# A change to a kernel

A Trainium2 kernel in Tile. Each change is traced through the code before it is run; then its result is given, and at the end why.

## The inputs

From the reference program:

~~~python
D_MODEL = 1024
BATCH = 1
SEQ = 256
DEPTH = 2
N_MIXERS = 2
N_A_LAYERS = (DEPTH + 1) // 2
N_B_LAYERS = DEPTH // 2
GLA_HEADS = 4
GLA_DK = (D_MODEL // 2) // GLA_HEADS
GLA_DV = D_MODEL // GLA_HEADS
GLA_GATE_RANK = 16
GLA_GATE_NORM = 16.0
GLA_CHUNK = 64
GLA_QK = GLA_HEADS * GLA_DK
GLA_V = GLA_HEADS * GLA_DV
GLA_IN = 2 * GLA_QK + 2 * GLA_V + 2 * GLA_GATE_RANK
DIFF_HEADS = 8
DIFF_DH = D_MODEL // DIFF_HEADS // 2
DIFF_QK = DIFF_HEADS * 2 * DIFF_DH
DIFF_V = DIFF_HEADS * 2 * DIFF_DH
DIFF_IN = 2 * DIFF_QK + DIFF_V
Q_BLOCK = 128
REL_BUCKETS = 32
REL_MAX_DIST = 128
D_FF = 2816
EPS = 1e-6
kernel_name = "hybrid_gla_diffattn_macaron_encoder"
_drawn_inputs = setup_inputs
def setup_inputs(seed: int = 0) -> dict:
    key = jax.random.key(seed)
    ks = jax.random.split(key, 16)
    f32 = jnp.float32
    nrm = lambda k, shape, s: jax.random.normal(k, shape, f32) * s
    return {
        "x": nrm(ks[0], (BATCH, SEQ, D_MODEL), 1.0),
        "norm_g": 1.0 + nrm(ks[1], (DEPTH, 3, D_MODEL), 0.02),
        "ffn_w_gu": nrm(ks[2], (DEPTH, 2, D_MODEL, 2 * D_FF), D_MODEL ** -0.5),
        "ffn_w_down": nrm(ks[3], (DEPTH, 2, D_FF, D_MODEL), D_FF ** -0.5),
        "gla_w_in": nrm(ks[4], (N_A_LAYERS, D_MODEL, GLA_IN), D_MODEL ** -0.5),
        "gla_w_gate2": nrm(ks[5], (N_A_LAYERS, 2, GLA_GATE_RANK, GLA_QK), GLA_GATE_RANK ** -0.5),
        "gla_b_gate": nrm(ks[6], (N_A_LAYERS, 2, GLA_QK), 0.1),
        "gla_o_norm_g": 1.0 + nrm(ks[7], (N_A_LAYERS, GLA_DV), 0.02),
        "gla_w_out": nrm(ks[8], (N_A_LAYERS, GLA_V, D_MODEL), GLA_V ** -0.5),
        "diff_w_in": nrm(ks[9], (N_B_LAYERS, D_MODEL, DIFF_IN), D_MODEL ** -0.5),
        "diff_qk_norm_g": 1.0 + nrm(ks[10], (N_B_LAYERS, 2, DIFF_DH), 0.02),
        "diff_lambda": nrm(ks[11], (N_B_LAYERS, 4, DIFF_DH), 0.1),
        "diff_subln_g": 1.0 + nrm(ks[12], (N_B_LAYERS, 2 * DIFF_DH), 0.02),
        "diff_w_out": nrm(ks[13], (N_B_LAYERS, DIFF_V, D_MODEL), DIFF_V ** -0.5),
        "rel_bias_table": nrm(ks[14], (REL_BUCKETS, DIFF_HEADS), 0.5),
    }
def setup_inputs(seed=0):
    import zlib
    import numpy as np
    out = dict(_drawn_inputs(seed))
    spreads = {}
    factors = {'gla_o_norm_g': 4.221, 'diff_qk_norm_g': 4.228, 'diff_subln_g': 6.63}
    for name, (base, spread) in spreads.items():
        noise = np.random.default_rng([zlib.crc32(name.encode()), seed]).standard_normal(out[name].shape)
        drawn = base * np.exp(spread * noise) if base else spread * noise
        out[name] = __import__('jax').numpy.asarray(drawn.astype(out[name].dtype))
    for name, factor in factors.items():
        out[name] = (out[name] * factor).astype(out[name].dtype)
    return out
~~~

## The kernel

This version passes the check below.

~~~python
import math
from contextlib import ExitStack
import numpy as np
import concourse.bass as bass
import concourse.tile as tile
from concourse import mybir
from concourse._compat import with_exitstack
F32 = mybir.dt.float32
FR = mybir.dt.float32r
I32 = mybir.dt.int32
AF = mybir.ActivationFunctionType
ALU = mybir.AluOpType
AX = mybir.AxisListType
P = 128
T = 256
D = 1024
KD = D // P
FF = 2816
NFB = FF // P
EPS = 1e-6
GH, DK, DV = 4, 128, 256
DH = 8
LAM_INIT = 0.8 - 0.6 * math.exp(-0.3)
LEVELS = (64, 32, 16, 8, 4, 2, 1)
CW = 256
N_STAGE = 3
N_W = 4
LOOK_DMA = 5
LOOK_SPLIT = 2
def weight_plan(w):
    plan = []
    def cols(a, start, width=CW):
        plan.append((a[:, start : start + width], KD, width))
    def ffn(i, j):
        gu, down = w["ffn_w_gu"][i, j], w["ffn_w_down"][i, j]
        for c in range(FF // CW):
            cols(gu, c * CW)
            cols(gu, FF + c * CW)
        for dc in range(D // CW):
            for k0 in range(0, NFB, KD):
                n = min(KD, NFB - k0)
                plan.append((down[k0 * P : (k0 + n) * P, dc * CW : (dc + 1) * CW], n, CW))
    ffn(0, 0)
    gla = w["gla_w_in"][0]
    cols(gla, gla.shape[1] - P, P)
    for c in (0, 2, 1, 3, 4, 5, 6, 7, 8, 9, 10, 11):
        cols(gla, c * CW)
    for c in range(4):
        cols(w["gla_w_out"][0], c * CW)
    ffn(0, 1)
    ffn(1, 0)
    for c in (0, 4, 1, 5, 2, 6, 3, 7, 8, 9, 10, 11):
        cols(w["diff_w_in"][0], c * CW)
    for c in range(4):
        cols(w["diff_w_out"][0], c * CW)
    ffn(1, 1)
    return plan
@with_exitstack
def trunk(ctx: ExitStack, tc: tile.TileContext, ins, out):
    nc = tc.nc
    mm = nc.tensor.matmul
    const = ctx.enter_context(tc.tile_pool(name="const", bufs=1))
    stage = ctx.enter_context(tc.tile_pool(name="stage", bufs=N_STAGE))
    wpool = ctx.enter_context(tc.tile_pool(name="wpool", bufs=N_W))
    xpool = ctx.enter_context(tc.tile_pool(name="xpool", bufs=1))
    ev = ctx.enter_context(tc.tile_pool(name="ev", bufs=2))
    small = ctx.enter_context(tc.tile_pool(name="small", bufs=2))
    psA = ctx.enter_context(tc.tile_pool(name="psA", bufs=6, space=bass.MemoryType.PSUM))
    psB = ctx.enter_context(tc.tile_pool(name="psB", bufs=2, space=bass.MemoryType.PSUM))
    dram = ctx.enter_context(tc.tile_pool(name="dram", bufs=1, space=bass.MemoryType.DRAM))
    plan = weight_plan(ins)
    staged, split = {}, {}
    state = {"dma": 0, "split": 0, "use": 0}
    def prefetch(n):
        while state["dma"] < min(len(plan), n + LOOK_DMA + 1):
            i = state["dma"]
            src, nk, width = plan[i]
            t = stage.tile([P, KD, CW], F32, tag="stage", name=f"stage{i}")
            nc.sync.dma_start(t[:, :nk, :width], src.rearrange("(k p) n -> p k n", p=P))
            staged[i] = t
            state["dma"] += 1
    def split_weights(n):
        while state["split"] < min(len(plan), n + LOOK_SPLIT + 1):
            i = state["split"]
            _, nk, width = plan[i]
            t = staged.pop(i)
            w = wpool.tile([P, KD, 2, CW], FR, tag="w", name=f"w{i}")
            step = 2 if i < 2 else 4
            for k0 in range(0, nk, step):
                ks = slice(k0, min(k0 + step, nk))
                nc.scalar.activation(w[:, ks, 0, :width], t[:, ks, :width], AF.Copy)
                nc.vector.tensor_tensor(
                    out=w[:, ks, 1, :width], in0=t[:, ks, :width],
                    in1=w[:, ks, 0, :width].bitcast(F32), op=ALU.subtract,
                )
            split[i] = w
            state["split"] += 1
    def next_weights():
        n = state["use"]
        state["use"] += 1
        prefetch(n)
        split_weights(n)
        return split.pop(n)
    def mm1(ps, w, ms, act, k, first, last):
        mm(ps, lhsT=w[:, k, 0, ms], rhs=act[:, k, 0, :], start=first, stop=False)
        mm(ps, lhsT=w[:, k, 0, ms], rhs=act[:, k, 1, :], start=False, stop=False)
        mm(ps, lhsT=w[:, k, 1, ms], rhs=act[:, k, 0, :], start=False, stop=last)
    def project1(w, act, name):
        ps = psA.tile([P, 2, T], F32, tag="A", name=name)
        for b in range(2):
            for k in range(KD):
                mm1(ps[:, b, :], w, slice(b * P, (b + 1) * P), act, k, k == 0, k == KD - 1)
        return ps
    def mm3(ps, w, ms, act, k, first, last, wk=None):
        wk = k if wk is None else wk
        mm(ps, lhsT=w[:, wk, 0, ms], rhs=act[:, k, :, :], start=first, stop=False)
        mm(ps[:, 0:T], lhsT=w[:, wk, 1, ms], rhs=act[:, k, 0, :], start=False, stop=last)
    def project(w, act, name):
        banks = []
        for b in range(2):
            ps = psA.tile([P, 512], F32, tag="A", name=f"{name}_{b}")
            for k in range(KD):
                mm3(ps, w, slice(b * P, (b + 1) * P), act, k, k == 0, k == KD - 1)
            banks.append(ps)
        return banks
    def project_tok(w, act, name):
        ps = psA.tile([P, 2, CW], F32, tag="A", name=name)
        for t in range(2):
            ts_ = slice(t * P, (t + 1) * P)
            for k in range(KD):
                mm(ps[:, t, :], lhsT=act[:, k, 0, ts_], rhs=w[:, k, 0, :], start=k == 0, stop=False)
                mm(ps[:, t, :], lhsT=act[:, k, 0, ts_], rhs=w[:, k, 1, :], start=False, stop=False)
                mm(ps[:, t, :], lhsT=act[:, k, 1, ts_], rhs=w[:, k, 0, :], start=False, stop=k == KD - 1)
        return ps
    def join(banks, out_t):
        h = ev.tile([P, 2, T], F32, tag="half", name="half")
        for b, ps in enumerate(banks):
            nc.scalar.copy(h[:, b, :], ps[:, T:512])
            nc.vector.tensor_tensor(out=out_t[:, b, :], in0=ps[:, 0:T], in1=h[:, b, :], op=ALU.add)
    def rsqrt(v, shape, name):
        y = small.tile(shape, F32, tag=f"rs_y{shape[1]}", name=f"{name}_y")
        t = small.tile(shape, F32, tag=f"rs_t{shape[1]}", name=f"{name}_t")
        nc.vector.tensor_scalar(out=t.bitcast(I32), in0=v.bitcast(I32), scalar1=1, scalar2=None, op0=ALU.logical_shift_right)
        nc.vector.tensor_scalar(out=y.bitcast(I32), in0=t.bitcast(I32), scalar1=-1.0, scalar2=float(0x5F3759DF), op0=ALU.mult, op1=ALU.add)
        for _ in range(3):
            nc.vector.scalar_tensor_tensor(out=t, in0=y, scalar=-0.5, in1=y, op0=ALU.mult, op1=ALU.mult)
            nc.vector.tensor_tensor(out=t, in0=t, in1=v, op=ALU.mult)
            nc.vector.scalar_tensor_tensor(out=y, in0=t, scalar=1.5, in1=y, op0=ALU.add, op1=ALU.mult)
        return y
    cst = const.tile([P, 2 * P + 8], F32, name="cst")
    warm = const.tile([P, 1], F32, name="warm")
    nc.vector.memset(warm, 0.0)
    nc.scalar.activation(warm, warm, AF.Silu)
    nc.scalar.dma_start(cst, ins["c_mats"])
    ident = cst[:, 0:P]
    tri = cst[:, P : 2 * P]
    inv_d, inv_dv, inv_dh2, sel64 = (cst[:, 2 * P + a : 2 * P + b] for a, b in ((0, 1), (1, 2), (2, 3), (4, 6)))
    NG = 48
    rows = const.tile([NG, P], F32, name="rows")
    nc.scalar.dma_start(rows, ins["norm_g"].rearrange("l s (k p) -> (l s k) p", p=P))
    par = const.tile([P, NG], F32, name="par")
    par2 = const.tile([P, 5], F32, name="par2")
    def load_params():
        rows2 = const.tile([5, P], F32, name="rows2")
        nc.sync.dma_start(rows2[0:2, :], ins["gla_o_norm_g"].rearrange("o (k p) -> (o k) p", p=P))
        nc.sync.dma_start(rows2[2:3, :], ins["diff_subln_g"])
        for i in range(2):
            for j in range(2):
                nc.sync.dma_start(rows2[3 + i : 4 + i, j * 64 : (j + 1) * 64], ins["diff_qk_norm_g"][0, i : i + 1, :])
        pst = psB.tile([P, 512], F32, tag="B", name="ps_rows2")
        nc.tensor.transpose(out=pst[:, 0:5], in_=rows2, identity=ident[0:5, 0:5])
        nc.scalar.copy(par2, pst[:, 0:5])
    x = xpool.tile([P, KD, T], F32, tag="x", name="x")
    class Norm:
        def __init__(self, idx):
            self.idx = idx
            self.x2 = xpool.tile([P, KD, 2, T], FR, tag="x2", name=f"x2_{idx}")
            self.acc = ev.tile([P, T], F32, tag="acc", name=f"acc{idx}")
        def block(self, d):
            self.split(d, x[:, d, :])
            self.square(d)
        def split(self, d, src):
            g = par[:, self.idx * KD + d : self.idx * KD + d + 1]
            nc.scalar.activation(self.x2[:, d, 0, :], src, AF.Copy, scale=g)
            nc.vector.scalar_tensor_tensor(
                out=self.x2[:, d, 1, :], in0=src, scalar=g,
                in1=self.x2[:, d, 0, :].bitcast(F32), op0=ALU.mult, op1=ALU.subtract,
            )
        def square(self, d):
            if d == 0:
                nc.scalar.activation(self.acc, x[:, d, :], AF.Square)
            else:
                sq = ev.tile([P, T], F32, tag="sq", name="sq")
                nc.scalar.activation(sq, x[:, d, :], AF.Square)
                nc.vector.tensor_tensor(out=self.acc, in0=self.acc, in1=sq, op=ALU.add)
        def finish(self):
            self.stats()
            self.spread()
        def stats(self):
            ps = psB.tile([P, 512], F32, tag="B", name=f"ps_ms{self.idx}")
            for t in range(2):
                mm(ps[:, t : t + 1], lhsT=self.acc[:, t * P : (t + 1) * P], rhs=inv_d, start=True, stop=True)
            self.var = small.tile([P, 2], F32, tag="var", name=f"var{self.idx}")
            nc.vector.tensor_scalar(out=self.var, in0=ps[:, 0:2], scalar1=EPS, scalar2=None, op0=ALU.add)
            self.r = rsqrt(self.var, [P, 2], f"r{self.idx}")
        def spread(self):
            ps = psB.tile([P, 512], F32, tag="B", name=f"ps_r{self.idx}")
            for t in range(2):
                mm(ps[:, t * P : (t + 1) * P], lhsT=self.r[:, t : t + 1].broadcast_to([P, P]), rhs=ident, start=True, stop=True)
            self.rb = ev.tile([P, 1, T], F32, tag="rb", name=f"rb{self.idx}")
            nc.scalar.copy(self.rb, ps[:, None, 0:T])
            self.rb2 = self.rb.broadcast_to([P, 2, T])
    def down(act, nk, coef, norm):
        for dc in range(D // CW):
            banks = [psA.tile([P, 512], F32, tag="A", name=f"ps_d{dc}_{b}") for b in range(2)]
            for k0 in range(0, nk, KD):
                w = next_weights()
                n = min(KD, nk - k0)
                for b in range(2):
                    for k in range(n):
                        mm3(banks[b], w, slice(b * P, (b + 1) * P), act, k0 + k, k0 + k == 0, k0 + k == nk - 1, wk=k)
            finish_block(banks, dc, coef, norm)
    def finish_block(banks, dc, coef, norm):
        for b, ps in enumerate(banks):
            d = 2 * dc + b
            for h in range(ps.shape[1] // T):
                nc.vector.scalar_tensor_tensor(
                    out=x[:, d, :], in0=ps[:, h * T : (h + 1) * T], scalar=coef,
                    in1=x[:, d, :], op0=ALU.mult, op1=ALU.add,
                )
            if norm is not None:
                norm.block(d)
        if norm is None:
            store(dc)
    def out_proj(act, norm, parts, late):
        held = []
        for dc in range(2):
            banks = [psA.tile([P, T], F32, tag="A", name=f"ps_w{dc}_{b}") for b in range(2)]
            held.append((banks, next_weights()))
        def slices(banks, w, ks):
            for b in range(2):
                for k in ks:
                    mm1(banks[b], w, slice(b * P, (b + 1) * P), act, k, k == 0, k == KD - 1)
        for n, ks in enumerate(parts):
            for dc in range(2):
                slices(*held[dc], ks)
                if n == len(parts) - 1:
                    finish_block(held[dc][0], dc, 1.0, norm)
            if n < len(late):
                late[n]()
        for dc in range(2, 4):
            ps = psA.tile([P, 2, T], F32, tag="A", name=f"ps_w{dc}")
            banks = [ps[:, b, :] for b in range(2)]
            slices(banks, next_weights(), range(KD))
            finish_block(banks, dc, 1.0, norm)
    def store(dc):
        ps = psB.tile([P, 512], F32, tag="B", name=f"ps_o{dc}")
        for t in range(2):
            for b in range(2):
                nc.tensor.transpose(
                    out=ps[:, t * T + b * P : t * T + (b + 1) * P],
                    in_=x[:, 2 * dc + b, t * P : (t + 1) * P], identity=ident,
                )
        o = ev.tile([P, 2, T], F32, tag="half", name="o_tm")
        nc.scalar.copy(o, ps.rearrange("p (t c) -> p t c", t=2))
        nc.sync.dma_start(out[0].rearrange("(t p) c -> p t c", p=P)[:, :, dc * CW : (dc + 1) * CW], o)
    def first_norm():
        n = Norm(0)
        with ExitStack() as xctx:
            xp = xctx.enter_context(tc.tile_pool(name="xin", bufs=1))
            x_tm = xp.tile([P, 2, D], F32, name="x_tm")
            for t in range(2):
                nc.sync.dma_start(x_tm[:, t, :], ins["x"][0, t * P : (t + 1) * P, :])
            prefetch(0)
            pst = psB.tile([P, 512], F32, tag="B", name="ps_rows")
            nc.tensor.transpose(out=pst[:, 0:NG], in_=rows, identity=ident[0:NG, 0:NG])
            nc.scalar.copy(par, pst[:, 0:NG])
            tiles = []
            for kp in range(KD // 2):
                tiles.append(psA.tile([P, 512], F32, tag="A", name=f"ps_x{kp}"))
            for t in range(2):
                for k in range(KD):
                    nc.tensor.transpose(
                        out=tiles[k // 2][:, (k % 2) * T + t * P : (k % 2) * T + (t + 1) * P],
                        in_=x_tm[:, t, k * P : (k + 1) * P], identity=ident,
                    )
            for k in range(KD):
                n.split(k, tiles[k // 2][:, (k % 2) * T : (k % 2 + 1) * T])
            split_weights(0 - LOOK_SPLIT)
            for kp in range(KD // 2):
                nc.vector.tensor_copy(x[:, 2 * kp : 2 * kp + 2, :], tiles[kp].rearrange("p (k t) -> p k t", k=2))
            for k in range(KD):
                n.square(k)
        return n
    def ffn(norm, nxt, first=False):
        with ExitStack() as fctx:
            fp = fctx.enter_context(tc.tile_pool(name="ffn", bufs=2))
            a2 = fp.tile([P, NFB, 2, T], FR, tag="a2", name="a2", bufs=1)
            for c in range(FF // CW):
                if first and c == 3:
                    load_params()
                    relative_bias()
                pg = project(next_weights(), norm.x2, f"ps_g{c}")
                if c == 0:
                    norm.finish()
                gate = fp.tile([P, 2, T], F32, tag="gate", name="gate")
                join(pg, gate)
                nc.vector.tensor_tensor(out=gate, in0=gate, in1=norm.rb2, op=ALU.mult)
                sg = fp.tile([P, 2, T], F32, tag="sg", name="sg")
                nc.scalar.activation(sg, gate, AF.Silu)
                nc.vector.tensor_tensor(out=sg, in0=sg, in1=norm.rb2, op=ALU.mult)
                pu = project(next_weights(), norm.x2, f"ps_u{c}")
                up = fp.tile([P, 2, T], F32, tag="up", name="up")
                join(pu, up)
                nc.vector.tensor_tensor(out=up, in0=up, in1=sg, op=ALU.mult)
                cs = slice(2 * c, 2 * c + 2)
                nc.scalar.activation(a2[:, cs, 0, :], up, AF.Copy)
                nc.vector.tensor_tensor(out=a2[:, cs, 1, :], in0=up, in1=a2[:, cs, 0, :].bitcast(F32), op=ALU.subtract)
            n2 = Norm(nxt) if nxt is not None else None
            down(a2, NFB, 0.5, n2)
        return n2
    def gla(norm, nxt):
        QK = KD // 2
        with ExitStack() as gctx:
            gp = gctx.enter_context(tc.tile_pool(name="gla", bufs=1))
            w2g = gp.tile([P, 2, GH * DK], F32, name="w2g")
            nc.gpsimd.memset(w2g[64:128], 0.0)
            for d in range(2):
                nc.sync.dma_start(w2g[96 + 16 * d : 112 + 16 * d, d, :], ins["gla_w_gate2"][0, d])
                nc.sync.dma_start(w2g[64:65, d, :], ins["gla_b_gate"][0, d : d + 1, :])
            masks = gp.tile([P, len(LEVELS), P], I32, name="masks")
            nc.sync.dma_start(masks, ins["c_masks"])
            qk = gp.tile([P, 2, 8, P], F32, name="qk")
            sd = gp.tile([P, 2, GH, P], F32, name="sd")
            sx = gp.tile([P, 2, GH, P], F32, name="sx")
            v_tm = gp.tile([P, 2, GH * DV], F32, name="v_tm")
            g_tm = gp.tile([P, 2, GH * DV], F32, name="g_tm")
            with tc.tile_pool(name="glb", bufs=2) as lp:
                lr = lp.tile([P, T], F32, tag="lr", name="lr", bufs=1)
                w = next_weights()
                ps = psB.tile([P, 512], F32, tag="B", name="ps_lr")
                for k in range(KD):
                    mm1(ps[:, 0:T], w, slice(0, P), norm.x2, k, k == 0, k == KD - 1)
                norm.stats()
                def qk_block(i):
                    is_k, hp = i % 2, i // 2
                    pq = project1(next_weights(), norm.x2, f"ps_qk{i}")
                    if i == 0:
                        norm.spread()
                    dst = qk[:, is_k, 4 * hp : 4 * hp + 4, :].rearrange("p (h t) c -> p h (t c)", t=2)
                    if is_k:
                        nc.vector.tensor_tensor(out=dst, in0=pq, in1=norm.rb2, op=ALU.mult)
                    else:
                        nc.vector.scalar_tensor_tensor(out=dst, in0=pq, scalar=DK ** -0.5, in1=norm.rb2, op0=ALU.mult, op1=ALU.mult)
                def v_block(c):
                    pv = project_tok(next_weights(), norm.x2, f"ps_v{c}")
                    for t in range(2):
                        nc.scalar.activation(v_tm[:, t, c * CW : (c + 1) * CW], pv[:, t, :], AF.Copy, scale=norm.r[:, t : t + 1])
                def g_block(c):
                    pg = project_tok(next_weights(), norm.x2, f"ps_gg{c}")
                    for t in range(2):
                        nc.scalar.activation(g_tm[:, t, c * CW : (c + 1) * CW], pg[:, t, :], AF.Copy, scale=norm.r[:, t : t + 1])
                qk_block(0)
                nc.gpsimd.memset(lr[64:96], 1.0)
                nc.vector.tensor_tensor(out=lr[96:128], in0=ps[96:128, 0:T], in1=norm.rb[96:128, 0, :], op=ALU.mult)
                qk_block(1)
                pre = [lp.tile([P, 8, P + 1], F32, tag="pre", name=f"pre{d}") for d in range(2)]
                la = lp.tile([P, 4, 512], F32, tag="la", name="la", bufs=1)
                z = []
                for j in range(4):
                    t, d = divmod(j, 2)
                    ps = psA.tile([P, 512], F32, tag="A", name=f"ps_z{t}_{d}")
                    mm(ps, lhsT=lr[64:128, t * P : (t + 1) * P], rhs=w2g[64:128, d, :], start=True, stop=True)
                    z.append(ps)
                    nc.scalar.activation(la[:, j, :], ps, AF.Abs)
                nc.scalar.activation(la, la, AF.Exp, scale=-1.0)
                nc.scalar.activation(la, la, AF.Ln, bias=1.0)
                for j in range(4):
                    nc.vector.scalar_tensor_tensor(out=la[:, j, :], in0=z[j], scalar=0.0, in1=la[:, j, :], op0=ALU.min, op1=ALU.subtract)
                qk_block(2)
                qk_block(3)
                for gh in range(2):
                    for d in range(2):
                        if gh == 0:
                            nc.gpsimd.memset(pre[d][:, :, 0:1], 0.0)
                        ps = psA.tile([P, 4, P], F32, tag="A", name=f"ps_p{d}_{gh}")
                        for g in range(4):
                            hh = 2 * gh + g // 2
                            mm(ps[:, g, :], lhsT=la[:, 2 * (g % 2) + d, hh * P : (hh + 1) * P], rhs=tri, start=True, stop=True)
                        nc.scalar.copy(pre[d][:, 4 * gh : 4 * gh + 4, 1 : P + 1], ps)
                def scores(pairs, name, cross=False):
                    banks = []
                    for t in range(2):
                        ps = psA.tile([P, GH, P], F32, tag="A", name=f"{name}_{t}")
                        for hh in range(GH):
                            (q, k), b = pairs[hh // 2], hh % 2
                            mm(ps[:, hh, :], lhsT=k[:, 2 * b + t, :],
                               rhs=q[:, 2 * b + (1 - t if cross else t), :], start=True, stop=True)
                        banks.append(ps)
                    return banks
                def decayed(level, hp):
                    gs = slice(4 * hp, 4 * hp + 4)
                    pf, pb = pre[0][:, gs], pre[1][:, gs]
                    a = lp.tile([P, 2, 4, P], F32, tag="arg", name=f"arg{level}_{hp}")
                    if level == P:
                        av = a.rearrange("p q (h t) c -> p q h t c", t=2)
                        f4, b4 = (z.rearrange("p (h t) c -> p h t c", t=2) for z in (pf, pb))
                        bm = b4[:, :, 0, P : P + 1].broadcast_to([P, 2, P])
                        fm = f4[:, :, 0, P : P + 1].broadcast_to([P, 2, P])
                        nc.vector.tensor_tensor(out=av[:, 0, :, 0, :], in0=bm, in1=b4[:, :, 0, 0:P], op=ALU.subtract)
                        nc.vector.tensor_tensor(out=av[:, 1, :, 0, :], in0=fm, in1=f4[:, :, 0, 1 : P + 1], op=ALU.subtract)
                        nc.scalar.activation(av[:, :, :, 0, :], av[:, :, :, 0, :], AF.Exp)
                        nc.scalar.activation(av[:, 0, :, 1, :], f4[:, :, 1, 1 : P + 1], AF.Exp)
                        nc.scalar.activation(av[:, 1, :, 1, :], b4[:, :, 1, 0:P], AF.Exp)
                    else:
                        s, n = level, P // (2 * level)
                        def v4(z):
                            return z.rearrange("p g (n w) -> p g n w", w=2 * s)
                        f0, f1, b0 = v4(pf[:, :, 0:P]), v4(pf[:, :, 1 : P + 1]), v4(pb[:, :, 0:P])
                        fm = f0[:, :, :, s : s + 1].broadcast_to([P, 4, n, s])
                        bm = b0[:, :, :, s : s + 1].broadcast_to([P, 4, n, s])
                        aq, ak = v4(a[:, 0]), v4(a[:, 1])
                        lo, hi = slice(0, s), slice(s, 2 * s)
                        subs = [(aq[:, :, :, hi], f1[:, :, :, hi], fm), (aq[:, :, :, lo], bm, b0[:, :, :, lo])]
                        if s > 1:
                            subs += [(ak[:, :, :, lo], fm, f1[:, :, :, lo]), (ak[:, :, :, hi], b0[:, :, :, hi], bm)]
                        for o, i0, i1 in subs:
                            nc.vector.tensor_tensor(out=o, in0=i0, in1=i1, op=ALU.subtract)
                        n = 1 if s == 1 else 2
                        nc.scalar.activation(a[:, 0:n], a[:, 0:n], AF.Exp)
                    m = lp.tile([P, 2, 4, P], F32, tag="qkd", name=f"qkd{level}_{hp}")
                    if level == 1:
                        nc.vector.tensor_tensor(out=m[:, 0], in0=a[:, 0], in1=qk[:, 0, gs], op=ALU.mult)
                        return m[:, 0], qk[:, 1, gs]
                    nc.vector.tensor_tensor(out=m, in0=a, in1=qk[:, :, gs], op=ALU.mult)
                    return m[:, 0], m[:, 1]
                fill = [lambda c=c: v_block(c) for c in range(4)] + [lambda c=c: g_block(c) for c in range(4)]
                ps = scores([(qk[:, 0, gs], qk[:, 1, gs]) for gs in (slice(0, 4), slice(4, 8))], "ps_s0")
                for t in range(2):
                    nc.scalar.copy(sd[:, t], ps[t])
                for li, s in enumerate(LEVELS):
                    ms = [decayed(s, hp) for hp in range(2)]
                    if len(fill) > 1:
                        fill.pop(0)()
                    ps = scores(ms, f"ps_s{s}")
                    for t in range(2):
                        nc.vector.copy_predicated(sd[:, t], masks[:, li : li + 1, :].broadcast_to([P, GH, P]), ps[t])
                ps = scores([decayed(P, hp) for hp in range(2)], "ps_sx", cross=True)
                for t in range(2):
                    nc.scalar.copy(sx[:, t], ps[t])
                g_last = fill.pop(0)
                assert not fill
            with tc.tile_pool(name="glc", bufs=2) as op_:
                o2 = op_.tile([P, KD, 2, T], FR, name="o2", bufs=1)
                o = op_.tile([P, GH, 2, T], F32, name="o", bufs=1)
                held, tot = {}, {}
                def attend(hp):
                    tot[hp] = small.tile([P, 4], F32, tag="otot", name="otot")
                    for b in range(2):
                        hh = 2 * hp + b
                        ps = held[hh] = psA.tile([P, 2, DV], F32, tag="A", name=f"ps_av{hh}")
                        vs = slice(hh * DV, (hh + 1) * DV)
                        for it in range(2):
                            mm(ps[:, it, :], lhsT=sd[:, it, hh, :], rhs=v_tm[:, it, vs], start=True, stop=False)
                            mm(ps[:, it, :], lhsT=sx[:, 1 - it, hh, :], rhs=v_tm[:, 1 - it, vs], start=False, stop=True)
                        for it in range(2):
                            sq = op_.tile([P, DV], F32, tag="osq", name="osq")
                            nc.scalar.activation(sq, ps[:, it, :], AF.Square, accum_out=tot[hp][:, 2 * b + it : 2 * b + it + 1])
                def gate(hp):
                    gs = g_tm[:, :, 2 * hp * DV : 2 * (hp + 1) * DV]
                    nc.scalar.activation(gs, gs, AF.Silu)
                def normalize(hp):
                    var = small.tile([P, 4], F32, tag="ovar", name="ovar")
                    nc.vector.tensor_scalar(out=var, in0=tot[hp], scalar1=1.0 / DV, scalar2=EPS, op0=ALU.mult, op1=ALU.add)
                    ro = rsqrt(var, [P, 4], "ro")
                    for b in range(2):
                        hh = 2 * hp + b
                        for t in range(2):
                            nc.vector.scalar_tensor_tensor(
                                out=o[:, hh, t, :], in0=held[hh][:, t, :], scalar=ro[:, 2 * b + t : 2 * b + t + 1],
                                in1=g_tm[:, t, hh * DV : (hh + 1) * DV], op0=ALU.mult, op1=ALU.mult,
                            )
                        ps = psB.tile([P, 2, T], F32, tag="B", name=f"ps_oT{hh}")
                        for v in range(2):
                            for t in range(2):
                                nc.tensor.transpose(out=ps[:, v, t * P : (t + 1) * P], in_=o[:, hh, t, v * P : (v + 1) * P], identity=ident)
                        for v in range(2):
                            og = par2[:, v : v + 1]
                            nc.scalar.activation(o2[:, 2 * hh + v, 0, :], ps[:, v, :], AF.Copy, scale=og)
                            nc.vector.scalar_tensor_tensor(
                                out=o2[:, 2 * hh + v, 1, :], in0=ps[:, v, :], scalar=og,
                                in1=o2[:, 2 * hh + v, 0, :].bitcast(F32), op0=ALU.mult, op1=ALU.subtract,
                            )
                gate(0)
                attend(0)
                g_last()
                normalize(0)
                gate(1)
                attend(1)
                n2 = Norm(nxt)
                out_proj(o2, n2, [range(0, 4), range(4, 8)], [lambda: normalize(1)])
        return n2
    frel_d = dram.tile([DH, 2 * T - 1], F32, name="frel_d")
    def relative_bias():
        with tc.tile_pool(name="rel", bufs=1) as rp:
            tab = rp.tile([32, DH], F32, name="tab")
            nc.scalar.dma_start(tab, ins["rel_bias_table"])
            oh = rp.tile([32, 512], F32, name="oh")
            nc.scalar.dma_start(oh, ins["c_buckets"])
            ps = psB.tile([P, 512], F32, tag="B", name="ps_rel")
            mm(ps[0:DH, :], lhsT=tab, rhs=oh, start=True, stop=True)
            f = rp.tile([DH, 512], F32, name="f")
            nc.scalar.copy(f, ps[0:DH, :])
            nc.scalar.dma_start(frel_d, f[:, 0 : 2 * T - 1])
    def diff(norm, nxt):
        with ExitStack() as octx:
            dp = octx.enter_context(tc.tile_pool(name="dif", bufs=1))
            lamv = dp.tile([P, 4, 64], F32, name="lamv")
            nc.sync.dma_start(lamv, ins["diff_lambda"][0].rearrange("a b -> (a b)").partition_broadcast(P))
            lp_ = small.tile([P, 2, 64], F32, tag="lamp", name="lamp", bufs=1)
            lam4 = lamv.rearrange("p (a b) d -> p a b d", b=2)
            nc.vector.tensor_tensor(out=lp_, in0=lam4[:, :, 0, :], in1=lam4[:, :, 1, :], op=ALU.mult)
            le = small.tile([P, 2], F32, tag="lame", name="lame", bufs=1)
            nc.vector.tensor_reduce(out=le, in_=lp_, axis=AX.X, op=ALU.add)
            nc.scalar.activation(le, le, AF.Exp)
            nlam = small.tile([P, 1], F32, tag="nlam", name="nlam", bufs=1)
            nc.vector.tensor_tensor(out=nlam, in0=le[:, 1:2], in1=le[:, 0:1], op=ALU.subtract)
            nc.vector.tensor_scalar(out=nlam, in0=nlam, scalar1=-LAM_INIT, scalar2=None, op0=ALU.add)
            gqk = small.tile([P, 1], F32, tag="gqk", name="gqk", bufs=1)
            nc.vector.scalar_tensor_tensor(out=gqk, in0=par2[:, 3:4], scalar=0.125, in1=par2[:, 4:5], op0=ALU.mult, op1=ALU.mult)
            gsub = small.tile([P, 1], F32, tag="gsub", name="gsub", bufs=1)
            nc.vector.tensor_scalar(out=gsub, in0=par2[:, 2:3], scalar1=1.0 - LAM_INIT, scalar2=None, op0=ALU.mult)
            evx = small.tile([P, 2], F32, tag="evx", name="evx", bufs=1)
            o2 = dp.tile([P, KD, 2, T], FR, name="do2")
            d2 = octx.enter_context(tc.tile_pool(name="dif2", bufs=2))
            raw, tot, qkx, qkn, bias, sc, v_tm, dT = {}, {}, {}, {}, {}, {}, {}, {}
            def qk_block(hp, i):
                pq = raw[hp, i] = project_tok(next_weights(), norm.x2, f"ps_dqk{hp}_{i}")
                if hp == 0 and i == 0:
                    norm.stats()
                    nc.vector.tensor_scalar(out=evx, in0=norm.var, scalar1=EPS, scalar2=None, op0=ALU.mult)
                if i == 0:
                    tot[hp] = small.tile([P, 2, 2, 4], F32, tag="dtot", name=f"dtot{hp}")
                sq = d2.tile([P, 2, CW], F32, tag="dsq", name="dsq", bufs=3)
                nc.scalar.activation(sq, pq, AF.Square)
                nc.vector.tensor_reduce(out=tot[hp][:, i], in_=sq.rearrange("p t (g d) -> p t g d", d=64), axis=AX.X, op=ALU.add)
            def qk_stats(hp):
                bias[hp] = d2.tile([P, 2, 2, T], F32, tag="bias", name=f"bias{hp}")
                for qt in range(2):
                    src = bass.AP(frel_d.tensor, frel_d.offset + 2 * hp * (2 * T - 1) + P * qt, [[1, P], [2 * T - 1, 2], [1, T]])
                    nc.sync.dma_start(bias[hp][:, qt], src)
                for t in range(2):
                    nc.vector.tensor_scalar(out=tot[hp][:, :, t, :], in0=tot[hp][:, :, t, :], scalar1=1.0 / 64, scalar2=evx[:, t : t + 1], op0=ALU.mult, op1=ALU.add)
                r = rsqrt(tot[hp].rearrange("p i t g -> p (i t g)"), [P, 16], "dr").rearrange("p (i t g) -> p i t g", i=2, t=2)
                qkx[hp] = d2.tile([P, 2, 2, CW], F32, tag="qkx", name=f"qkx{hp}")
                for i in range(2):
                    v4 = [z.rearrange("p t (g d) -> p t g d", d=64) for z in (qkx[hp][:, i], raw.pop((hp, i)))]
                    nc.vector.tensor_tensor(out=v4[0], in0=v4[1], in1=r[:, i, :, :, None].broadcast_to([P, 2, 4, 64]), op=ALU.mult)
            def qk_norm(hp):
                qkn[hp] = d2.tile([P, 2, 2, T], F32, tag="qkn", name=f"qkn{hp}")
                for i in range(2):
                    ps = psB.tile([P, 2, T], F32, tag="B", name=f"ps_f{hp}_{i}")
                    for b in range(2):
                        for t in range(2):
                            nc.tensor.transpose(out=ps[:, b, t * P : (t + 1) * P], in_=qkx[hp][:, i, t, b * P : (b + 1) * P], identity=ident)
                    if i == 0:
                        nc.scalar.copy(qkn[hp][:, 0, :, ::-1], ps)
                    else:
                        nc.scalar.activation(qkn[hp][:, 1], ps, AF.Copy, scale=gqk)
            def softmax(hp, b):
                hd = 2 * hp + b
                ps = [psA.tile([P, 512], F32, tag="A", name=f"ps_sc{hd}_{c}") for c in range(2)]
                for qt in range(2):
                    for c in range(2):
                        rs = slice(64 * c, 64 * c + 64)
                        mm(ps[c][:, qt * T : (qt + 1) * T], lhsT=qkn[hp][rs, 0, b, qt * P : (qt + 1) * P], rhs=qkn[hp][rs, 1, b, :], start=True, stop=True)
                s = sc[hd] = d2.tile([P, 2, 2, T], F32, tag="s", name=f"s{hd}")
                mx = small.tile([P, 4], F32, tag="mx", name="mx")
                sm = small.tile([P, 4], F32, tag="sm", name="sm")
                for c in range(2):
                    for qt in range(2):
                        nc.vector.tensor_tensor_reduce(
                            out=s[:, c, qt, :], in0=ps[c][:, qt * T : (qt + 1) * T], in1=bias[hp][:, qt, b, :], scale=1.0,
                            scalar=-3.0e38, op0=ALU.add, op1=ALU.max, accum_out=mx[:, 2 * c + qt : 2 * c + qt + 1],
                        )
                nc.vector.tensor_scalar(out=mx, in0=mx, scalar1=-1.0, scalar2=None, op0=ALU.mult)
                for c in range(2):
                    for qt in range(2):
                        j = 2 * c + qt
                        nc.scalar.activation(s[:, c, qt, :], s[:, c, qt, :], AF.Exp, bias=mx[:, j : j + 1], accum_out=sm[:, j : j + 1])
                nc.vector.reciprocal(out=sm, in_=sm)
                nc.vector.tensor_scalar(out=sm[:, 2:4], in0=sm[:, 2:4], scalar1=nlam, scalar2=None, op0=ALU.mult)
                for qt in range(2):
                    nc.vector.tensor_scalar(out=s[:, 0, qt, :], in0=s[:, 0, qt, :], scalar1=sm[:, qt : qt + 1], scalar2=None, op0=ALU.mult)
                    nc.vector.scalar_tensor_tensor(out=s[:, 0, qt, :], in0=s[:, 1, qt, :], scalar=sm[:, 2 + qt : 3 + qt], in1=s[:, 0, qt, :], op0=ALU.mult, op1=ALU.add)
            def flip(hp):
                dT[hp] = d2.tile([P, 2, 2, T], F32, tag="dT", name=f"dT{hp}", bufs=3)
                for b in range(2):
                    hd = 2 * hp + b
                    s = sc.pop(hd)
                    pT = psB.tile([P, 512], F32, tag="B", name=f"ps_T{hd}")
                    for kt in range(2):
                        for qt in range(2):
                            nc.tensor.transpose(out=pT[:, kt * T + qt * P : kt * T + (qt + 1) * P], in_=s[:, 0, qt, kt * P : (kt + 1) * P], identity=ident)
                    nc.scalar.copy(dT[hp][:, b], pT.rearrange("p (k q) -> p k q", k=2))
            def v_block(c):
                pv = project_tok(next_weights(), norm.x2, f"ps_dv{c}")
                v_tm[c] = d2.tile([P, 2, CW], F32, tag="v", name="dv_tm")
                for t in range(2):
                    nc.scalar.activation(v_tm[c][:, t, :], pv[:, t, :], AF.Copy, scale=norm.r[:, t : t + 1])
            def attend(c):
                po = psA.tile([P, 2, 2, P], F32, tag="A", name=f"ps_do{c}")
                dtot = small.tile([P, 4], F32, tag="dotot", name="dotot")
                for b in range(2):
                    for qt in range(2):
                        for kt in range(2):
                            mm(po[:, b, qt, :], lhsT=dT[c][:, b, kt, qt * P : (qt + 1) * P], rhs=v_tm[c][:, kt, b * P : (b + 1) * P], start=kt == 0, stop=kt == 1)
                for b in range(2):
                    for qt in range(2):
                        sq = d2.tile([P, P], F32, tag="dosq", name="dosq")
                        nc.scalar.activation(sq, po[:, b, qt, :], AF.Square, accum_out=dtot[:, 2 * b + qt : 2 * b + qt + 1])
                nc.vector.tensor_scalar(out=dtot, in0=dtot, scalar1=1.0 / P, scalar2=EPS, op0=ALU.mult, op1=ALU.add)
                ro = rsqrt(dtot, [P, 4], "dro")
                o = d2.tile([P, 4, P], F32, tag="dsq", name="do", bufs=3)
                nc.vector.tensor_tensor(out=o, in0=po.rearrange("p b q d -> p (b q) d"), in1=ro[:, :, None].broadcast_to([P, 4, P]), op=ALU.mult)
                ps = psB.tile([P, 2, T], F32, tag="B", name=f"ps_doT{c}")
                for b in range(2):
                    for qt in range(2):
                        nc.tensor.transpose(out=ps[:, b, qt * P : (qt + 1) * P], in_=o[:, 2 * b + qt, :], identity=ident)
                hs = slice(2 * c, 2 * c + 2)
                nc.scalar.activation(o2[:, hs, 0, ::-1], ps, AF.Copy, scale=gsub)
                nc.vector.scalar_tensor_tensor(
                    out=o2[:, hs, 1, ::-1], in0=ps, scalar=gsub, in1=o2[:, hs, 0, ::-1].bitcast(F32),
                    op0=ALU.mult, op1=ALU.subtract,
                )
            qk_block(0, 0)
            qk_block(0, 1)
            qk_block(1, 0)
            qk_stats(0)
            for hp in range(4):
                if hp < 3:
                    qk_block(hp + 1, 1)
                else:
                    v_block(1)
                qk_norm(hp)
                if hp > 0:
                    flip(hp - 1)
                softmax(hp, 0)
                if hp < 2:
                    qk_block(hp + 2, 0)
                elif hp == 2:
                    v_block(0)
                else:
                    attend(0)
                    v_block(2)
                softmax(hp, 1)
                if hp < 3:
                    qk_stats(hp + 1)
            attend(1)
            v_block(3)
            flip(3)
            attend(2)
            n2 = Norm(nxt)
            out_proj(o2, n2, [range(0, 4), range(4, 6), range(6, 8)], [lambda: attend(3)])
        return n2
    norm = first_norm()
    norm = ffn(norm, 1, first=True)
    norm = gla(norm, 2)
    norm = ffn(norm, 3)
    norm = ffn(norm, 4)
    norm = diff(norm, 5)
    ffn(norm, None)
def constants():
    i = np.arange(P)
    mats = np.zeros((P, 2 * P + 8), np.float32)
    mats[:, 0:P] = np.eye(P)
    mats[:, P : 2 * P] = (i[:, None] <= i[None, :]) / 16.0
    mats[:, 2 * P + 0] = 1.0 / D
    mats[:, 2 * P + 1] = 1.0 / DV
    mats[:, 2 * P + 2] = 1.0 / P
    mats[:64, 2 * P + 4] = 1.0 / 64
    mats[64:, 2 * P + 5] = 1.0 / 64
    xor = i[:, None] ^ i[None, :]
    masks = np.stack([(xor >= s) & (xor < 2 * s) for s in LEVELS], 1).astype(np.int32)
    rel = np.arange(-(T - 1), T)
    n = np.abs(rel)
    nf = np.maximum(n, 1).astype(np.float32)
    large = 8 + (np.log(nf / np.float32(8)) / np.float32(math.log(16)) * np.float32(8)).astype(np.int32)
    bucket = (rel > 0) * 16 + np.where(n < 8, n, np.minimum(large, 15))
    onehot = np.zeros((32, 512), np.float32)
    onehot[bucket, np.arange(2 * T - 1)] = 1.0
    return {"c_mats": mats, "c_masks": masks, "c_buckets": onehot}
_INS = [
    "x", "norm_g", "ffn_w_gu", "ffn_w_down", "gla_w_in", "gla_w_gate2", "gla_b_gate", "gla_o_norm_g",
    "gla_w_out", "diff_w_in", "diff_qk_norm_g", "diff_lambda", "diff_subln_g", "diff_w_out", "rel_bias_table",
]
def kernel(**inputs):
    import concourse.bacc as bacc
    from concourse.bass_utils import run_bass_kernel_spmd
    nc = bacc.Bacc("TRN2", target_bir_lowering=False, num_devices=1)
    host = {n: np.ascontiguousarray(inputs[n]) for n in _INS}
    host.update(constants())
    arrays, aps = {}, {}
    for name, a in host.items():
        arrays[f"in_{name}_dram"] = a
        aps[name] = nc.dram_tensor(f"in_{name}_dram", a.shape, mybir.dt.from_np(a.dtype), kind="ExternalInput").ap()
    out = nc.dram_tensor("out_0_dram", (1, T, D), F32, kind="ExternalOutput").ap()
    with tile.TileContext(nc) as tc:
        trunk(tc, aps, out)
    r = run_bass_kernel_spmd(nc, [arrays], core_ids=[0])
    return r.results[0]["out_0_dram"]
~~~

## The check

Each version is built for the chip and then run in the instruction-level simulator with its race detector on. The run must end, and the outputs must be finite and agree with the reference within bounds. A version can fail by a data race, a semaphore race, a deadlock, NaN or inf, wrong values, a read of memory that it has not written, or a refusal by the build. The simulator fills memory that was never written with NaN and refuses most reads of bytes that still belong to an earlier tile. Tile gives a tile its slot at its first write; tiles of one tag take their slots in the order in which the code first writes them, while other ready work may be reordered; a deadlock over slots is found when the kernel is built.

## Change 1, to the kernel above

~~~diff
--- before.py
+++ after.py
@@ -24,9 +24,9 @@
 LEVELS = (64, 32, 16, 8, 4, 2, 1)
 CW = 256
 N_STAGE = 3
-N_W = 4
+N_W = 5
 LOOK_DMA = 5
-LOOK_SPLIT = 2
+LOOK_SPLIT = 3
 def weight_plan(w):
     plan = []
     def cols(a, start, width=CW):
@@ -105,9 +105,11 @@
         mm(ps, lhsT=w[:, k, 0, ms], rhs=act[:, k, 0, :], start=first, stop=False)
         mm(ps, lhsT=w[:, k, 0, ms], rhs=act[:, k, 1, :], start=False, stop=False)
         mm(ps, lhsT=w[:, k, 1, ms], rhs=act[:, k, 0, :], start=False, stop=last)
-    def project1(w, act, name):
+    def project1(w, act, name, between=None):
         ps = psA.tile([P, 2, T], F32, tag="A", name=name)
         for b in range(2):
+            if b and between is not None:
+                between()
             for k in range(KD):
                 mm1(ps[:, b, :], w, slice(b * P, (b + 1) * P), act, k, k == 0, k == KD - 1)
         return ps
@@ -332,9 +334,8 @@
             nc.sync.dma_start(masks, ins["c_masks"])
             qk = gp.tile([P, 2, 8, P], F32, name="qk")
             sd = gp.tile([P, 2, GH, P], F32, name="sd")
-            sx = gp.tile([P, 2, GH, P], F32, name="sx")
             v_tm = gp.tile([P, 2, GH * DV], F32, name="v_tm")
-            g_tm = gp.tile([P, 2, GH * DV], F32, name="g_tm")
+            la = gp.tile([P, 4, 512], F32, tag="g", name="la")
             with tc.tile_pool(name="glb", bufs=2) as lp:
                 lr = lp.tile([P, T], F32, tag="lr", name="lr", bufs=1)
                 w = next_weights()
@@ -342,9 +343,9 @@
                 for k in range(KD):
                     mm1(ps[:, 0:T], w, slice(0, P), norm.x2, k, k == 0, k == KD - 1)
                 norm.stats()
-                def qk_block(i):
+                def qk_block(i, between=None):
                     is_k, hp = i % 2, i // 2
-                    pq = project1(next_weights(), norm.x2, f"ps_qk{i}")
+                    pq = project1(next_weights(), norm.x2, f"ps_qk{i}", between)
                     if i == 0:
                         norm.spread()
                     dst = qk[:, is_k, 4 * hp : 4 * hp + 4, :].rearrange("p (h t) c -> p h (t c)", t=2)
@@ -363,19 +364,19 @@
                 qk_block(0)
                 nc.gpsimd.memset(lr[64:96], 1.0)
                 nc.vector.tensor_tensor(out=lr[96:128], in0=ps[96:128, 0:T], in1=norm.rb[96:128, 0, :], op=ALU.mult)
-                qk_block(1)
                 pre = [lp.tile([P, 8, P + 1], F32, tag="pre", name=f"pre{d}") for d in range(2)]
-                la = lp.tile([P, 4, 512], F32, tag="la", name="la", bufs=1)
                 z = []
+                def gate_logits():
+                    for j in range(4):
+                        t, d = divmod(j, 2)
+                        ps = psA.tile([P, 512], F32, tag="A", name=f"ps_z{t}_{d}")
+                        mm(ps, lhsT=lr[64:128, t * P : (t + 1) * P], rhs=w2g[64:128, d, :], start=True, stop=True)
+                        z.append(ps)
+                        nc.scalar.activation(la[:, j, :], ps, AF.Abs)
+                qk_block(1, gate_logits)
+                nc.scalar.activation(la, la, AF.Exp, scale=-1.0)
                 for j in range(4):
-                    t, d = divmod(j, 2)
-                    ps = psA.tile([P, 512], F32, tag="A", name=f"ps_z{t}_{d}")
-                    mm(ps, lhsT=lr[64:128, t * P : (t + 1) * P], rhs=w2g[64:128, d, :], start=True, stop=True)
-                    z.append(ps)
-                    nc.scalar.activation(la[:, j, :], ps, AF.Abs)
-                nc.scalar.activation(la, la, AF.Exp, scale=-1.0)
-                nc.scalar.activation(la, la, AF.Ln, bias=1.0)
-                for j in range(4):
+                    nc.scalar.activation(la[:, j, :], la[:, j, :], AF.Ln, bias=1.0)
                     nc.vector.scalar_tensor_tensor(out=la[:, j, :], in0=z[j], scalar=0.0, in1=la[:, j, :], op0=ALU.min, op1=ALU.subtract)
                 qk_block(2)
                 qk_block(3)
@@ -434,6 +435,7 @@
                         return m[:, 0], qk[:, 1, gs]
                     nc.vector.tensor_tensor(out=m, in0=a, in1=qk[:, :, gs], op=ALU.mult)
                     return m[:, 0], m[:, 1]
+                g_tm = gp.tile([P, 2, GH * DV], F32, tag="g", name="g_tm")
                 fill = [lambda c=c: v_block(c) for c in range(4)] + [lambda c=c: g_block(c) for c in range(4)]
                 ps = scores([(qk[:, 0, gs], qk[:, 1, gs]) for gs in (slice(0, 4), slice(4, 8))], "ps_s0")
                 for t in range(2):
@@ -446,6 +448,7 @@
                     for t in range(2):
                         nc.vector.copy_predicated(sd[:, t], masks[:, li : li + 1, :].broadcast_to([P, GH, P]), ps[t])
                 ps = scores([decayed(P, hp) for hp in range(2)], "ps_sx", cross=True)
+                sx = gp.tile([P, 2, GH, P], F32, name="sx")
                 for t in range(2):
                     nc.scalar.copy(sx[:, t], ps[t])
                 g_last = fill.pop(0)
@@ -541,7 +544,7 @@
                     nc.vector.tensor_scalar(out=evx, in0=norm.var, scalar1=EPS, scalar2=None, op0=ALU.mult)
                 if i == 0:
                     tot[hp] = small.tile([P, 2, 2, 4], F32, tag="dtot", name=f"dtot{hp}")
-                sq = d2.tile([P, 2, CW], F32, tag="dsq", name="dsq", bufs=3)
+                sq = d2.tile([P, 2, CW], F32, tag="dsq", name="dsq")
                 nc.scalar.activation(sq, pq, AF.Square)
                 nc.vector.tensor_reduce(out=tot[hp][:, i], in_=sq.rearrange("p t (g d) -> p t g d", d=64), axis=AX.X, op=ALU.add)
             def qk_stats(hp):
@@ -594,7 +597,7 @@
                     nc.vector.tensor_scalar(out=s[:, 0, qt, :], in0=s[:, 0, qt, :], scalar1=sm[:, qt : qt + 1], scalar2=None, op0=ALU.mult)
                     nc.vector.scalar_tensor_tensor(out=s[:, 0, qt, :], in0=s[:, 1, qt, :], scalar=sm[:, 2 + qt : 3 + qt], in1=s[:, 0, qt, :], op0=ALU.mult, op1=ALU.add)
             def flip(hp):
-                dT[hp] = d2.tile([P, 2, 2, T], F32, tag="dT", name=f"dT{hp}", bufs=3)
+                dT[hp] = d2.tile([P, 2, 2, T], F32, tag="dT", name=f"dT{hp}")
                 for b in range(2):
                     hd = 2 * hp + b
                     s = sc.pop(hd)
@@ -617,11 +620,11 @@
                             mm(po[:, b, qt, :], lhsT=dT[c][:, b, kt, qt * P : (qt + 1) * P], rhs=v_tm[c][:, kt, b * P : (b + 1) * P], start=kt == 0, stop=kt == 1)
                 for b in range(2):
                     for qt in range(2):
-                        sq = d2.tile([P, P], F32, tag="dosq", name="dosq")
+                        sq = d2.tile([P, P], F32, tag="dosq", name="dosq", bufs=1)
                         nc.scalar.activation(sq, po[:, b, qt, :], AF.Square, accum_out=dtot[:, 2 * b + qt : 2 * b + qt + 1])
                 nc.vector.tensor_scalar(out=dtot, in0=dtot, scalar1=1.0 / P, scalar2=EPS, op0=ALU.mult, op1=ALU.add)
                 ro = rsqrt(dtot, [P, 4], "dro")
-                o = d2.tile([P, 4, P], F32, tag="dsq", name="do", bufs=3)
+                o = d2.tile([P, 4, P], F32, tag="dsq", name="do")
                 nc.vector.tensor_tensor(out=o, in0=po.rearrange("p b q d -> p (b q) d"), in1=ro[:, :, None].broadcast_to([P, 4, P]), op=ALU.mult)
                 ps = psB.tile([P, 2, T], F32, tag="B", name=f"ps_doT{c}")
                 for b in range(2):
@@ -643,6 +646,8 @@
                 else:
                     v_block(1)
                 qk_norm(hp)
+                if hp == 3:
+                    attend(0)
                 if hp > 0:
                     flip(hp - 1)
                 softmax(hp, 0)
@@ -651,7 +656,6 @@
                 elif hp == 2:
                     v_block(0)
                 else:
-                    attend(0)
                     v_block(2)
                 softmax(hp, 1)
                 if hp < 3:
~~~

### Trace

1. Hunks in order.
- `N_W` 4→5, `LOOK_SPLIT` 2→3: tag "w" gains a slot and splitting runs one weight further ahead.
- `project1` gains `between`, called between halves b=0 and b=1 of one psA tile.
- Pool "gla": `sx` and `g_tm` are declared later. `la` moves into `gp` under tag "g", bufs 1.
- `qk_block` passes `between` on.
- The `ps_z` matmuls and Abs move into `gate_logits`, inside `qk_block(1)`. Ln is split per j.
- `g_tm` takes tag "g", shared with `la`.
- `sx` is declared just before its copies.
- "dsq" goes 3→2 at both sites, "dT" 3→2, "dosq" 2→1.
- `attend(0)` moves ahead of `flip(2)` at hp == 3.

2. SBUF, per partition. The Trainium skill, "SBUF — State Buffer", gives about 208 KiB (212992 B) usable. A "w" slot is 8×2×256×4 = 16384 B.
Resident pools: stage 24576, wpool 81920, xpool 8192+16384 = 24576, ev 2×(2048+1024+1024+1024) = 10240.
const: cst 1056, warm 4, rows 512, par 192, par2 20, rows2 512 = 2296.
small, bufs 2: rs_y2/rs_t2 32, var 16, rs_y4/rs_t4 64, rs_y16/rs_t16 256, otot 32, ovar 32, dtot 128, mx 32, sm 32, dotot 32 = 656. Bufs 1: lamp 512, lame 8, nlam, gqk, gsub 12, evx 8 = 540. Total 1196.
Resident sum: 144804 B.

3. Phase ffn. a2 is 22×2×256×4 = 45056, and gate, sg, up are 3×2×2048 = 12288. That gives 202148. Pool "rel" in the first ffn adds 32+2048+2048 = 4128, giving 206276 B, about 6,500 B under the limit.

4. Phase gla. gp: w2g 4096, masks 3584, qk 8192, sd 4096, v_tm 8192, "g" 8192, sx 4096 = 40448.
glb: lr 1024, pre 2×8×129×4 = 8256, arg 8192, qkd 8192 = 25664.
Sum: 144804+40448+25664 = 210916 B, leaving about 1,900 B. glc is 16384+8192+2048 = 26624, so 211876 B, leaving about 1,000 B.
Does per-tile padding consume that? About 28 tiny slots exist. Padding to 32 B each adds some 600 B and fits. Padding to 128 B each adds about 3 KiB and would not fit. The allocator's lines are not printed, so padding and exact limit are not settled here.

5. Phase diff. dp: lamv 1024, do2 16384 = 17408. d2: dsq 4096, bias 8192, qkx 8192, qkn 8192, s 8192, dT 8192, v 4096, dosq 512 = 49664. Sum 211876 B, again about 1,000 B below the limit. The unpadded totals fit in all three phases.

6. Weight pipeline slots. `next_weights` for n splits up to n+3 and DMAs up to n+5. Writing w(n+3) with five slots needs w(n−2) released. Does `out_proj` hold too many? It takes A and B=A+1 before any matmul. At n=B the split of B+3 needs w(B−2) = w(A−1) released. In gla that is the weight of `g_last()`, whose matmuls are already written; in diff it is `v_block(3)`'s, also written. At n=A+2, w(A+5) needs w(A), whose slices are complete by then. Stage: DMA n+5 needs stage n+2 released, and the split of n+2 was issued at n−1. In `first_norm`, `split_weights(0 - LOOK_SPLIT)` bounds at −3+3+1 = 1, so only w0 is split, as intended. `staged.pop(n+3)` always finds its entry since 5 ≥ 3. No cycle forms.

7. `gate_logits` and psA (6 slots). ps_qk0 is released by its DVE read. ps_qk1 is first written at b=0, then z0..z3: five live at most besides ps_qk0. ps_qk2 can take ps_qk0's slot or ps_qk1's. ps_qk1's evacuation needs only `norm.rb2` and the b=1 matmuls. The z tiles release after the DVE min/subtract, which depends on Abs, Exp and Ln and on no later slot. Inputs of the z matmuls: `lr[64:96]` memset and `lr[96:128]` are written before `qk_block(1, gate_logits)`, and `w2g` is loaded at the top. `norm.spread()` ran in `qk_block(0)`.

8. Accumulation bits. Is a group open when z starts? The Trainium skill, "PSUM — Partial Sum Buffer", says a first matmul clears bits only in its own bank. The b=0 group ended at k=7 with `stop=last` before `between()`, and each z tile is a full separate bank. The b=1 start clears bits but leaves b=0 data intact. `ps` inside `gate_logits` is local, so the `ps_lr` read above it is unaffected. `z` holds four entries once `qk_block(1, ...)` returns.

9. Ln per slice. Exp covers all of `la` after four Abs writes; then Ln on `la[:, j, :]` precedes the DVE op on the same slice. Each element gets min(z,0) − ln(1+exp(−|z|)), unchanged. ScalarE touches only SBUF in Ln, so no new PSUM pairing arises with the DVE read of `z[j]`; Abs and that read are linked through `la`.

10. Tag "g". Sizes match: 4×512×4 = 2×1024×4 = 8192. The last reader of `la` is the `ps_p` matmul with `lhsT=la[...]` at gh=1, d=1. First write of `g_tm`: `fill` pops at li=0..3 are v_block 0..3, li=4..6 are g_block 0..2, and `g_last` is g_block(3). So g_tm is first written at li=4, long after `ps_p`, which does not depend on it. `gate(0)` reads columns 0:512 (blocks 0,1); `gate(1)` reads 512:1024 after `g_last()`. The closure `g_block` resolves `g_tm` at call time, after assignment. No read of `la` follows.

11. `sx` is written for both t by the copies and read only in `attend`. The default tag `sx` is its own slot in the still open `gp`.

12. "dT", two slots. Order: flip(0) at hp=1, flip(1) at hp=2. At hp=3: `v_block(1)`, `qk_norm(3)`, `attend(0)`, `flip(2)`. dT2 needs dT0 released, and `attend(0)` now precedes it, with dT[0] and `v_tm[0]` (hp=2) both written. dT3 needs dT1, released by `attend(1)`, which stands before `flip(3)`. Tag "v": v2 waits on v0, freed by `attend(0)`; v3 waits on v1, freed by `attend(1)`. Tag "s": s6 waits on s4, freed by `flip(2)`, still written first. Acyclic.

13. psA at the moved `attend(0)`. Raw tiles (3,0) and (3,1) were consumed by `qk_stats(3)` at the end of hp=2... `qk_block(3, 1)` ran at the head of hp=2 and `qk_block(3, 0)` in hp=1, so both existed. Only `pv` of v_block(1) and `po` are live.

14. "dsq" and "dosq". Each `sq` is written by Square and read at once by the reduce; each `o` is read by four transposes needing one psB slot, whose holders drain independently. "dosq" is write-only, so with one slot each Square waits for the release of the one before, a chain on ScalarE with no loop. During the late `attend(3)`, four held banks plus `po` make five of six.

15. Weighing. No slot cycle, stale read or value change follows from the printed lines. The riskiest new access is the first write of `g_tm` into `la`'s slot, closed by the `ps_p` matmuls standing before `g_tm = gp.tile(...)` and every `g_block`. The open risk is space: 211876 B against about 208 KiB before padding, where a refusal would come first. The forecast is a pass.

Verdict before the run: it passes the check (chance of passing: 72 in 100).

### Result

The version passed the check.

## Why change 1 passed

A near version read memory that it had not written, or went out of bounds:

~~~text
RuntimeError: Attempt to read data for sbuf tensor sx_2852 (id: 241) accessed memory that's potentially conflicting with
  - a2_190 (line 300, id: 29)
~~~

From that version to this one:

~~~diff
--- before.py
+++ after.py
@@ -449,7 +449,7 @@
                         nc.vector.copy_predicated(sd[:, t], masks[:, li : li + 1, :].broadcast_to([P, GH, P]), ps[t])
                 ps = scores([decayed(P, hp) for hp in range(2)], "ps_sx", cross=True)
+                sx = gp.tile([P, 2, GH, P], F32, name="sx")
                 for t in range(2):
-                    sx = gp.tile([P, 2, GH, P], F32, name="sx")
-                nc.scalar.copy(sx[:, t], ps[t])
+                    nc.scalar.copy(sx[:, t], ps[t])
                 g_last = fill.pop(0)
                 assert not fill
~~~

The change moves the declaration of `sx` down to the cross-chunk scores, so its first writes must cover everything that `attend` reads. `attend` reads `sx[:, 1 - it, hh, :]` for `it` = 0 and 1, that is both halves. In the passing version one `sx = gp.tile([P, 2, GH, P], F32, name="sx")` stands before `for t in range(2):`, and `nc.scalar.copy(sx[:, t], ps[t])` inside the loop writes both halves of that one tile.

In the near version the loop holds only the `gp.tile` call. The single copy runs after the loop with `t` = 1, so `sx[:, 0]` is never written. The matmul at `it` = 1 reads `sx[:, 0, hh, :]`. The message names the tensors `sx_2852` and `a2_190`, not the instruction, but that matmul line is the only reader of `sx` and `sx[:, 0]` is the only half left unwritten, so it is the refused read. `a2` belongs to the closed pool "ffn", whose bytes `sx` took over.

The deciding rule comes from the message and the check: most reads of bytes that still belong to an earlier tile are refused, as this matmul's is. On a chip that matmul would likely use leftover bytes as scores (not run). The new sharing of tag "g" holds because the `ps_p` matmuls, the last readers of `la`, precede every `g_block` call.

The trace in hindsight. Step 11 decided it: both halves of `sx` are written before `attend` reads them. The totals recount as 144804, 206276, 210916 and 211876 B. Step 15 ranked the first write of `g_tm` as the riskiest access, while the near version broke at `sx`, which got two lines. Step 4 rested on allocator lines that are not printed and guessed at padding and the exact limit. The pass settles that doubt: the build found room in every phase, and found no slot cycle with `N_W = 5`, "dT" and "dsq" at two slots and "dosq" at one.

To carry over. When a tile's declaration is moved next to the loop that fills it, check that one `tile()` call precedes the loop and that the writes inside it cover every index the later readers use, here `sx[:, 0]` and `sx[:, 1]` against `sx[:, 1 - it, hh, :]`.
